# A change to a kernel

A Trainium2 kernel in Tile for eight cores. Each change is traced through the code before it is run; then its result is given, and at the end why.

## The inputs

From the reference program:

~~~python
D_MODEL = 1024
BATCH = 1
SEQ = 1024
DEPTH = 2
CHUNK = 64
EPS = 1e-6
NEG_INF = -1e30
Q_BLOCK = 128
N_MIXERS = 4
GROUP_W = D_MODEL // N_MIXERS
D_MIX = N_MIXERS * GROUP_W
HEAD_DIM = 64
POOL_WINDOWS = (2, 4, 8, 16)
N_POOL_GROUPS = len(POOL_WINDOWS)
POOL_GROUP = GROUP_W // N_POOL_GROUPS
CA_HEADS = GROUP_W // HEAD_DIM
CA_LEFT_CHUNKS = 8
CA_MAX_REL = 256
CA_REL_SIZE = CHUNK + CA_MAX_REL
SA_HEADS = GROUP_W // HEAD_DIM
IDX_HEADS = 8
IDX_DIM = 64
TOPK_MAX = 256
MLA_HEADS = 4
MLA_NOPE = 64
MLA_ROPE = 32
MLA_V = GROUP_W // MLA_HEADS
Q_LORA = 256
KV_LORA = 128
ROPE_BASE = 10000.0
T5_BUCKETS = 32
T5_MAX_DIST = 128
D_FF = -(-8 * D_MODEL // (3 * 256)) * 256
IN_NAMES = tuple(n for n, _ in IN_SPLITS)
IN_OFFSETS = tuple(int(o) for o in np.cumsum([w for _, w in IN_SPLITS])[:-1])
IN_WIDTH = sum(w for _, w in IN_SPLITS)
kernel_name = 'hybrid_parallel_head_group_streaming_encoder'
_drawn_inputs = setup_float32
def setup_float32(seed: int = 0) -> dict:
    key = jax.random.key(0)
    ks = jax.random.split(key, 24)
    f32 = jnp.float32
    def nrm(k, shape, s):
        return jax.random.normal(k, shape, f32) * s
    def gain(k, shape):
        return 1.0 + 0.05 * jax.random.normal(k, shape, f32)
    L = DEPTH
    return {
        'x': nrm(ks[0], (BATCH, SEQ, D_MODEL), 1.0),
        'c': nrm(ks[1], (BATCH, D_MODEL), 1.0),
        't5_table': nrm(ks[2], (T5_BUCKETS, SA_HEADS), 0.5),
        'w_mod': nrm(ks[3], (L, D_MODEL, 6 * D_MODEL), 0.5 * D_MODEL ** -0.5),
        'b_mod': nrm(ks[4], (L, 6 * D_MODEL), 0.02),
        'g_mix': gain(ks[5], (L, D_MODEL)),
        'w_in': nrm(ks[6], (L, D_MODEL, IN_WIDTH), D_MODEL ** -0.5),
        'pool_w': nrm(ks[7], (L, N_POOL_GROUPS, POOL_GROUP, POOL_GROUP), POOL_GROUP ** -0.5),
        'pool_scale': 1.0 + 0.1 * jax.random.normal(ks[8], (L, GROUP_W), f32),
        'ca_rel': nrm(ks[9], (L, CA_HEADS, CA_REL_SIZE), 0.5),
        'mla_g_cq': gain(ks[10], (L, Q_LORA)),
        'mla_g_ckv': gain(ks[11], (L, KV_LORA)),
        'mla_w_uq': nrm(ks[12], (L, Q_LORA, MLA_HEADS, MLA_NOPE + MLA_ROPE), Q_LORA ** -0.5),
        'mla_w_ukv': nrm(ks[13], (L, KV_LORA, MLA_HEADS, MLA_NOPE + MLA_V), KV_LORA ** -0.5),
        'g_group': gain(ks[14], (L, D_MIX)),
        'w_out': nrm(ks[15], (L, D_MIX, D_MODEL), D_MIX ** -0.5),
        'g_ffn': gain(ks[16], (L, D_MODEL)),
        'ffn_w1': nrm(ks[17], (L, D_MODEL, D_FF), D_MODEL ** -0.5),
        'ffn_w3': nrm(ks[18], (L, D_MODEL, D_FF), D_MODEL ** -0.5),
        'ffn_w2': nrm(ks[19], (L, D_FF, D_MODEL), D_FF ** -0.5),
        'g_final': gain(ks[20], (D_MODEL,)),
    }
def setup_float32(seed=0):
    import zlib
    import numpy as np
    out = dict(_drawn_inputs(seed))
    spreads = {}
    factors = {'pool_scale': 2.856, 'mla_g_cq': 8.0, 'mla_g_ckv': 4.849, 'g_ffn': 2.81}
    for name, (base, spread) in spreads.items():
        noise = np.random.default_rng([zlib.crc32(name.encode()), seed]).standard_normal(out[name].shape)
        drawn = base * np.exp(spread * noise) if base else spread * noise
        out[name] = jnp.asarray(drawn.astype(out[name].dtype))
    for name, factor in factors.items():
        out[name] = (out[name] * factor).astype(out[name].dtype)
    return out
def setup_inputs():
    return {k: jnp.asarray(v).astype(jnp.bfloat16) for k, v in setup_float32(0).items()}
~~~

## The kernel

This version passes the check below. Parts that the changes do not touch are left out, as marked.

~~~python
import math
import numpy as np
import concourse.bass as bass
from concourse import mybir
from concourse.expressions_rust import smax, smin
from concourse.kernels.custom_comms.mesh import tile_mesh_allgather_device
BF = mybir.dt.bfloat16
F16 = mybir.dt.float16
F32 = mybir.dt.float32
A = mybir.AluOpType
ACT = mybir.ActivationFunctionType
AX = mybir.AxisListType
NEG = -1.0e30
RG = [list(range(8))]
EPS = 1e-6
TOPK = 256
N_BISECT = 14
L = 2
DFF = 2816
T5_EDGES = (1, 2, 3, 4, 5, 6, 7, 8, 12, 16, 23, 32, 46, 64, 91)
POOL0, CAQ0, CAK0, CAV0, SAQ0 = 0, 256, 512, 768, 1024
SAK0, SAV0, IQ0, IK0, IW0 = 1280, 1344, 1408, 1920, 1984
CQ0, CKV0, KR0 = 1992, 2248, 2376
X_CAK, X_CAV = 0, 256
X_CKV, X_CKVT, X_KRT = 0, 128, 256
X_SAV, X_SAK, X_U = 0, 64, 192
def input_shard_spec():
    return {"x": (None, ("core_a", "core_b", "hbm"), None)}
def _bucket(rel):
    n = np.abs(rel)
    b = np.zeros_like(n)
    for e in T5_EDGES:
        b += n >= e
    return b + np.where(rel > 0, 16, 0)
def _tables():
# ... lines 36 to 51 left out
    cosT = np.tile(np.concatenate([c, c], 0), (4, 1))
    sinT = np.tile(np.concatenate([-s, s], 0), (4, 1))
# ... lines 54 to 60 left out
    powr = np.tile(2.0 ** -(np.arange(24, dtype=np.float32) + 1.0), (128, 1))
    return dict(maskT=maskT, oh=oh, cam=cam, rope=rope, rc=rc, halo=halo, powr=powr,
                ident=np.eye(128, dtype=np.float32))
def _to_bf16(a):
    import ml_dtypes
    return np.ascontiguousarray(a).astype(ml_dtypes.bfloat16)
def kernel(tc, ins, outs):
    nc = tc.nc
    out = outs[0]
    V, S, P, T, D = nc.vector, nc.scalar, nc.gpsimd, nc.tensor, nc.sync
# ... lines 71 to 79 left out
    scr_ca = nc.dram_tensor("scr_ca", [8, 768], BF)
    scr_t5 = nc.dram_tensor("scr_t5", [4, 1152], BF)
    pid = nc.partition_id()
    import contextlib
    es = contextlib.ExitStack()
    with es:
        up_ = es.enter_context(tc.sbuf_pool(name="shared", bufs=1))
        cp = es.enter_context(tc.sbuf_pool(name="const", bufs=1))
        wp = es.enter_context(tc.sbuf_pool(name="wts", bufs=1))
        ap = es.enter_context(tc.sbuf_pool(name="act", bufs=1))
        psS = es.enter_context(tc.psum_pool(name="psS", bufs=2))
        psZ = es.enter_context(tc.psum_pool(name="psZ", bufs=2))
        psT = es.enter_context(tc.psum_pool(name="psT", bufs=2))
        NSLOT = 7
        uo = {}
        top = 0
        for nm, nb in (("wA", 11392), ("wB1", 8192), ("wB2", 6656), ("wC", 12288)):
            uo[nm] = top
# ... lines 98 to 113 left out
        def ut(shape, dt, tag, nm, bufs=1):
            return up_.tile(shape, dt, tag=tag, bufs=bufs, offset=uo[tag], name=nm)
        def wslot(shape, nm):
            return wp.tile(shape, BF, tag="w", bufs=NSLOT, name=nm)
        def zt(shape, nm, dt=F32):
            return psZ.tile(shape, dt, tag="z", name=nm)
        def st_(shape, nm):
            return psS.tile(shape, F32, tag="s", name=nm)
        def lnexp():
            S.preload_act_table_set("natural_log_exp_and_others")
        tmp1 = wslot([128, 6144], "tmp1")
        tmp2 = wslot([128, 6144], "tmp2")
        xnat = tmp1[:, 0:1024]
        ohs = tmp1[0:32, 1024:2176]
        R = tmp1[0:8, 2176:3456]
        r5 = tmp1[0:4, 3456:4608]
        wuq = tmp1[:, 4608:6144].rearrange("p (l k n) -> p l k n", l=2, k=2)
        bts = [tmp2[:, 2048 * q:2048 * q + 2048].rearrange("p (h n) -> p h n", h=2) for q in range(2)]
        c8 = ap.tile([8, 128], BF, name="c8")
        S.dma_start(out=c8[:], in_=ins["c"][0, :].rearrange("(a p) -> a p", p=128))
        wm1 = wslot([128, 8, 256], "wm1")
        D.dma_start(out=wm1[:], in_=ins["w_mod"][0, :, bass.ds(pid * 256, 256)].rearrange("(k p) c -> p k c", p=128))
        idb = cp.tile([128, 128], BF, name="idb")
        S.dma_start(out=idb[:], in_=d_id[:, :])
        vn1 = tmp2[:, 4096:4224]
        S.dma_start(out=xnat, in_=ins["x"][0, :, :])
        S.dma_start(out=vn1[0:96, :], in_=ins["b_mod"].rearrange("l (a p) -> (l a) p", p=128))
        S.dma_start(out=vn1[96:112, :], in_=ins["g_mix"].rearrange("l (a p) -> (l a) p", p=128))
        S.dma_start(out=vn1[112:128, :], in_=ins["g_ffn"].rearrange("l (a p) -> (l a) p", p=128))
        vn2 = tmp2[0:34, 4224:4352]
        def win_tiles(l):
            return {nm: ut([128, 8, n], BF, "w" + nm, f"w{nm}{l}") for nm, n in (("A", 712), ("B1", 512), ("B2", 416), ("C", 768))}
        def wsrc(l, c0, c1):
            return ins["w_in"][l, :, c0:c1].rearrange("(k p) c -> p k c", p=128)
        def load_winA(l, t):
            D.dma_start(out=t["A"][:, :, 384:712], in_=wsrc(l, 1664, 1992))
            D.dma_start(out=t["A"][:, :, 0:384], in_=wsrc(l, 1280, 1664))
        def load_winB(l, t):
            D.dma_start(out=t["B1"][:], in_=wsrc(l, 512, 1024))
            D.dma_start(out=t["B2"][:], in_=wsrc(l, 1992, 2408))
            D.dma_start(out=t["C"][:, :, 0:512], in_=wsrc(l, 0, 512))
            D.dma_start(out=t["C"][:, :, 512:768], in_=wsrc(l, 1024, 1280))
        wins = {0: win_tiles(0)}
        load_winA(0, wins[0])
        D.dma_start(out=vn2[0:16, :], in_=ins["g_group"].rearrange("l (a p) -> (l a) p", p=128))
        D.dma_start(out=vn2[16:24, :], in_=ins["g_final"].rearrange("(a p) -> a p", p=128))
        D.dma_start(out=vn2[24:28, :], in_=ins["pool_scale"].rearrange("l (a p) -> (l a) p", p=128))
        D.dma_start(out=vn2[28:32, :], in_=ins["mla_g_cq"].rearrange("l (a p) -> (l a) p", p=128))
        D.dma_start(out=vn2[32:34, :], in_=ins["mla_g_ckv"][:, :])
        rope = cp.tile([128, 2, 128], F32, name="rope")
        D.dma_start(out=rope[:], in_=d_rope[:, :, bass.ds(pid * 128, 128)])
        wukv = cp.tile([128, L, 4, 128], BF, name="wukv")
        D.dma_start(out=wukv[:].rearrange("p l h d -> p l (h d)"), in_=ins["mla_w_ukv"].rearrange("l p h d -> p l (h d)"))
        D.dma_start(out=wuq, in_=ins["mla_w_uq"].rearrange("l (k p) h d -> p l k (h d)", p=128))
        c8s = ap.tile([8, 128], BF, name="c8s")
        S.activation(c8s[:], c8[:], ACT.Silu)
        lnexp()
        pc = zt([128, 8], "pc", BF)
        T.transpose(pc[:], c8s[:], idb[0:8, 0:8])
        cT = cp.tile([128, 8], BF, name="cT")
        V.tensor_copy(cT[:], pc[:])
        pm = zt([128, 2], "pm")
        for j in range(2):
            for k in range(8):
                T.matmul(pm[:, j:j + 1], wm1[:, k, j * 128:(j + 1) * 128], cT[:, k:k + 1], start=k == 0, stop=k == 7)
        m1s = ap.tile([128, 2], F32, name="m1s")
        V.tensor_copy(m1s[:], pm[:])
        m1 = cp.tile([128, 8, 2], F32, name="m1")
        tile_mesh_allgather_device(tc, m1[:], m1s[:], "R p f -> S p R f", replica_groups=RG)
        V.tensor_copy(wins[0]["B1"][0:1, 0, 0:1], m1[0:1, 0, 0:1])
        load_winB(0, wins[0])
        rcn = cp.tile([128, 2, 128], F32, name="rcn")
        D.dma_start(out=rcn[:], in_=d_rc[:, :, bass.ds(pid * 128, 128)])
        halo = cp.tile([128, 1], F32, name="halo")
        D.dma_start(out=halo[:], in_=d_halo[bass.ds(pid, 1), :, :].rearrange("a p c -> (a p) c"))
        powr = cp.tile([128, 24], F32, name="powr")
        D.dma_start(out=powr[:], in_=d_pow[:, :])
        mask = cp.tile([128, 1024], BF, name="mask")
        D.dma_start(out=mask[:], in_=d_mask[:, bass.ds((7 - pid) * 128, 1024)])
        cam = cp.tile([128, 640], BF, name="cam")
        D.dma_start(out=cam[:], in_=d_cam[bass.ds(pid, 1), :, :].rearrange("a p c -> (a p) c"))
        D.dma_start(out=ohs, in_=d_oh[:, bass.ds(pid * 128, 1152)])
        t5 = ap.tile([32, 4], BF, name="t5")
        D.dma_start(out=t5[:], in_=ins["t5_table"][:, :])
        car = tmp2[0:8, 4352:4672]
        D.dma_start(out=car, in_=ins["ca_rel"].rearrange("l h n -> (l h) n"))
        pwb = cp.tile([128, L, 2, 128], BF, name="pwb")
        P.memset(pwb[:], 0.0)
        for e in range(2):
            for l in range(L):
                D.dma_start(out=pwb[64 * e:64 * e + 64, l, :, 64 * e:64 * e + 64],
                            in_=ins["pool_w"][l].rearrange("(g e) c d -> e c g d", e=2)[e])
        id16 = cp.tile([128, 128], F16, name="id16")
        V.tensor_copy(id16[:], idb[:])
        onesb = cp.tile([128, 128], BF, name="onesb")
        V.memset(onesb[:], 1.0)
        zb = cp.tile([128, 128], BF, name="zb")
        V.memset(zb[:], 0.0)
        epst = cp.tile([128, 1], F32, name="epst")
        V.memset(epst[:], EPS)
        lnsc = cp.tile([128, 1], F32, name="lnsc")
        V.memset(lnsc[:], -0.5 * math.log(96.0))
        mask16 = cp.tile([128, 1024], BF, name="mask16")
        P.tensor_scalar(mask16[:], mask[:], 3.0e-26, None, op0=A.mult)
        qz = cp.tile([128, 4, 128], F16, name="qz")
        P.memset(qz[:], 0.0)
        qrz = cp.tile([128, 4, 128], F16, name="qrz")
        P.memset(qrz[:], 0.0)
        pv = psT.tile([128, 8, 128], BF, tag="t", name="pv")
        T.transpose(pv[:, 0, :], vn1, idb[:])
        T.transpose(pv[:, 1, 0:34], vn2, idb[0:34, 0:34])
        vec = cp.tile([128, 162], F32, name="vec")
        V.tensor_copy(vec[:, 0:128], pv[:, 0, :])
        V.tensor_copy(vec[:, 128:162], pv[:, 1, 0:34])
        def v_bmod(l, i):
            return vec[:, 48 * l + 8 * i:48 * l + 8 * i + 8]
        def v_gmix(l):
            return vec[:, 96 + 8 * l:104 + 8 * l]
        def v_gffn(l):
            return vec[:, 112 + 8 * l:120 + 8 * l]
        def v_ggrp(l, t):
            return vec[:, 128 + 8 * l + t:129 + 8 * l + t]
        v_gfin = vec[:, 144:152]
        def v_psc(l, t):
            return vec[:, 152 + 2 * l + t:153 + 2 * l + t]
        def v_gcq(l, t):
            return vec[:, 156 + 2 * l + t:157 + 2 * l + t]
        def v_gckv(l):
            return vec[:, 160 + l:161 + l]
        px = psT.tile([128, 8, 128], BF, tag="t", name="px")
        for k in range(8):
            T.transpose(px[:, k, :], xnat[:, k * 128:(k + 1) * 128], idb[:])
        xT = cp.tile([128, 8, 128], F32, name="xT")
        V.tensor_copy(xT[:], px[:])
        modv = cp.tile([128, L, 6, 8], F32, name="modv")
        V.tensor_tensor(modv[:, 0, 0:2, :], m1[:].rearrange("p (i r) j -> p i (r j)", i=2),
                        vec[:, 0:16].rearrange("p (i t) -> p i t", i=2), op=A.add)
        coefA = cp.tile([128, L, 2, 8], F32, name="coefA")
        def make_coef(l, i):
            g = v_gmix(l) if i == 0 else v_gffn(l)
            V.scalar_tensor_tensor(out=coefA[:, l, i, :], in0=modv[:, l, 3 * i + 1, :], scalar=1.0, in1=g,
                                   op0=A.add, op1=A.mult)
        make_coef(0, 0)
        def rstd_bcast(sqs, n, dim, bias=0.0, nm="", dt=F32):
            ps = zt([128, 128], f"ss{nm}")
            for q, sq in enumerate(sqs):
                T.matmul(ps[:], onesb[:], sq, start=q == 0, stop=q == len(sqs) - 1)
            r = ap.tile([128, 128], F32, name="rstd", bufs=2)
            S.activation(r[:], ps[:], ACT.Ln, bias=epst[:, 0:1], scale=1.0 / dim)
            if dt == F32:
                S.activation(r[:], r[:], ACT.Exp, bias=bias, scale=-0.5)
                return r
            r16 = ap.tile([128, 128], dt, name="rstd16", bufs=2)
            S.activation(r16[:], r[:], ACT.Exp, bias=bias, scale=-0.5)
            return r16
        def residual(ps, l, gi):
            sq = ap.tile([128, 8, 128], BF, tag="sq", name="sq")
            pss = zt([128, 128], "ssr")
            for t in range(8):
                if ps is not None:
                    V.scalar_tensor_tensor(out=xT[:, t, :], in0=ps[:, t, :], scalar=modv[:, l, gi, t:t + 1],
                                           in1=xT[:, t, :], op0=A.mult, op1=A.add)
                S.activation(sq[:, t, :], xT[:, t, :], ACT.Square)
                T.matmul(pss[:], onesb[:], sq[:, t, :], start=t == 0, stop=t == 7)
            r = ap.tile([128, 128], F32, name="rstd", bufs=2)
            S.activation(r[:], pss[:], ACT.Ln, bias=epst[:, 0:1], scale=1.0 / 1024)
            r16 = ap.tile([128, 128], F16, name="rstd16", bufs=2)
            S.activation(r16[:], r[:], ACT.Exp, scale=-0.5)
            return r16
        def layernorm_T(l, i, r16):
            xa = ap.tile([128, 8, 128], F16, tag="hx", bufs=2, name="xa")
            h = ap.tile([128, 8, 128], F16, tag="hx", bufs=2, name="hT")
            for k in range(8):
                V.tensor_scalar(xa[:, k, :], xT[:, k, :], coefA[:, l, i, k:k + 1], None, op0=A.mult)
            for hh in range(2):
                V.tensor_tensor(xa[:, 4 * hh:4 * hh + 4, :], xa[:, 4 * hh:4 * hh + 4, :],
                                r16[:].unsqueeze(1).to_broadcast([128, 4, 128]), op=A.mult)
                for k in range(4 * hh, 4 * hh + 4):
                    if k % 2:
                        S.activation(h[:, k, :], xa[:, k, :], ACT.Identity, bias=modv[:, l, 3 * i, k:k + 1])
                    else:
                        V.tensor_scalar(h[:, k, :], xa[:, k, :], modv[:, l, 3 * i, k:k + 1], None, op0=A.add)
            return h
        def build_biases():
            V.tensor_copy(R[:, 0:576], car[:, 0:1].to_broadcast([8, 576]))
            V.tensor_copy(R[:, 576:896], car)
            V.tensor_copy(R[:, 896:1280], car[:, 319:320].to_broadcast([8, 384]))
            sh = smin(pid, 4) * 128
            D.dma_start(out=scr_ca[:, :], in_=R[:, bass.ds(sh, 768)])
            for q in range(3):
                p5 = zt([4, 384], f"p5{q}")
                T.matmul(p5[:], t5[:], ohs[:, q * 384:(q + 1) * 384], start=True, stop=True)
                V.tensor_copy(r5[:, q * 384:(q + 1) * 384], p5[:])
            D.dma_start(out=scr_t5[:, :], in_=r5)
            b5 = cp.tile([128, 4, 1024], BF, name="b5")
            src = scr_t5[:, :]
            for hp in range(2):
                bt = bts[hp]
                D.dma_start(out=bt, in_=bass.AP(src.tensor, 2304 * hp, [[1, 128], [1152, 2], [1, 1024]]))
                V.tensor_copy(b5[:, 2 * hp:2 * hp + 2, :], bt[:, :, ::-1])
            return b5
        def load_cabias(l):
            bc = ap.tile([128, 4, 640], BF, tag="E2a", name="bc")
            src = scr_ca[:, :]
            D.dma_start(out=bc[:], in_=bass.AP(src.tensor, 4 * 768 * l, [[1, 128], [768, 4], [1, 640]]))
            bcm = ap.tile([128, 4, 640], BF, name="bcm")
            P.tensor_tensor(bcm[:], bc[:, :, ::-1], cam[:].unsqueeze(1).to_broadcast([128, 4, 640]), op=A.add)
            return bcm
        wq = []
        for l in range(L):
            a = cp.tile([128, 2, 512], BF, name=f"wq{l}")
            src = wuq[:, l, :, :].rearrange("p k (h d) -> p k h d", h=4)
            for k in range(2):
                P.tensor_copy(a[:, k, 0:256].rearrange("p (h d) -> p h d", h=4), src[:, k, :, 0:64])
                P.tensor_copy(a[:, k, 256:384].rearrange("p (h d) -> p h d", h=4), src[:, k, :, 64:96])
                P.tensor_copy(a[:, k, 384:512].rearrange("p (h e d) -> p h e d", h=4, e=2)[:, :, 0, :], src[:, k, :, 80:96])
                P.tensor_copy(a[:, k, 384:512].rearrange("p (h e d) -> p h e d", h=4, e=2)[:, :, 1, :], src[:, k, :, 64:80])
            wq.append(a)
        ukT = []
        for l in range(L):
            pk = psT.tile([128, 2, 128], BF, tag="t", name=f"pk{l}")
            k2 = tmp2[:, 4672 + 256 * l:4928 + 256 * l].rearrange("p (a b) -> p a b", a=2)
            for hp in range(2):
                V.tensor_copy(k2[:, hp, :].rearrange("p (h d) -> p h d", h=2), wukv[:, l, 2 * hp:2 * hp + 2, 0:64])
                T.transpose(pk[:, hp, :], k2[:, hp, :], idb[:])
            a = cp.tile([128, 4, 128], BF, name=f"ukT{l}")
            P.memset(a[:], 0.0)
            for h in range(4):
                r = (h % 2) * 64
                V.tensor_copy(a[r:r + 64, h, :], pk[r:r + 64, h // 2, :])
            ukT.append(a)
        def mmT(ps, hT, cols):
            for k in range(8):
                T.matmul(ps, cols(k), hT[:, k, :], start=k == 0, stop=k == 7)
        state = {}
        def layer(l):
            W = wins[l]
            wo, ffn = state['wo'], state['ffn']
            bca = state['bca']
            wA, wB1, wB2, wC = W["A"], W["B1"], W["B2"], W["C"]
            hT = layernorm_T(l, 0, state['r16'])
            zk = zt([128, 128], f"zk{l}")
            for r in (0, 64):
                mmT(zk[r:r + 64, :], hT, lambda k: wA[:, k, IK0 - SAK0:IK0 - SAK0 + 64])
            e1s = ap.tile([128, 128], F16, name="e1s")
            V.tensor_copy(e1s[:], zk[:])
            E1 = ap.tile([128, 8, 128], F16, name="E1")
# ... lines 361 to 364 left out
            iw = ap.tile([128, 8], F32, name="iw")
# ... lines 366 to 369 left out
            iqT = ap.tile([128, 4, 128], F16, name="iqT")
            S.activation(iqT[:], zq[:], ACT.Copy)
            diag = ap.tile([128, 8, 128], F16, name="diag")
            for h in range(8):
                V.tensor_scalar(diag[:, h, :], id16[:], iw[:, h:h + 1], None, op0=A.mult)
            e2a = ap.tile([128, 512], F16, name="e2a")
            e2b = ap.tile([128, 384], F16, name="e2b")
            e2c = ap.tile([128, 224], F16, name="e2c")
            E2a = ap.tile([128, 8, 512], F16, tag="E2a", name="E2a")
            E2b = ap.tile([128, 8, 384], F16, name="E2b")
            E2c = ap.tile([128, 8, 224], F16, name="E2c")
# ... lines 381 to 392 left out
            junk = ap.tile([128, 128], F32, name="junkc")
            ssk = ap.tile([128, 1], F32, name="ssk")
# ... lines 395 to 408 left out
            V.tensor_tensor(t1[:], z5[:], rope[:], op=A.mult)
            V.tensor_tensor(e2b[:, X_KRT:X_KRT + 128], t1[:, 0, :], t1[:, 1, :], op=A.add)
            pt = psT.tile([128, 8, 128], F16, tag="t", name=f"ckvt{l}")
            T.transpose(pt[:, 0, :], e2b[:, X_CKV:X_CKV + 128], id16[:])
            S.activation(e2b[:, X_CKVT:X_CKVT + 128], pt[:, 0, :], ACT.Copy)
            tile_mesh_allgather_device(tc, E2b[:], e2b[:], "R p f -> S p R f", replica_groups=RG)
            zu = zt([128, 4, 128], f"zu{l}")
            for t in range(2):
                mmT(zu[:, t, :], hT, lambda k: wC[:, k, 128 * t:128 * t + 128])
            uE = ap.tile([128, 2, 144], F32, name="uE")
            S.activation(uE[:, :, 16:144], zu[:, 0:2, :], ACT.Copy)
            V.tensor_copy(e2c[:, X_U:X_U + 32].rearrange("p (a b) -> p a b", a=2), zu[:, 0:2, 112:128])
            zs = zt([128, 192], f"zs{l}")
# ... lines 422 to 425 left out
                T.matmul(zs[:, 0:64], hT[:, k, :], wA[:, k, SAV0 - SAK0:SAV0 - SAK0 + 64], start=k == 0, stop=k == 7)
            V.tensor_copy(e2c[:, 0:192], zs[:])
            tile_mesh_allgather_device(tc, E2c[:], e2c[:], "R p f -> S p R f", replica_groups=RG)
            z7 = zt([128, 4, 128], f"z7{l}")
            for t in range(2):
                mmT(z7[:, t, :], hT, lambda k: wC[:, k, 256 + 128 * t:384 + 128 * t])
            for t in range(2):
                mmT(z7[:, 2 + t, :], hT, lambda k: wC[:, k, 512 + 128 * t:640 + 128 * t])
            cqT = ap.tile([128, 2, 128], F16, name="cqT")
            S.activation(cqT[:], z7[:, 0:2, :], ACT.Copy, scale=0.125)
            for h in range(4):
                r = (h % 2) * 64
                V.tensor_scalar(qz[r:r + 64, h, :], z7[r:r + 64, 2 + h // 2, :], 0.125, None, op0=A.mult)
            z8 = zt([128, 2, 128], f"z8{l}")
            for t in range(2):
# ... lines 441 to 457 left out
            for h in range(4):
                r = 32 * h
                V.tensor_tensor(qrz[r:r + 32, h, :], t2[r:r + 32, 0, :], t2[r:r + 32, 1, :], op=A.add)
            zqa = zt([128, 4, 128], f"zqa{l}")
            for h in range(4):
                T.matmul(zqa[:, h, :], ukT[l][:, h, :], qn[:, h // 2, :], start=True, stop=True)
            qa = ap.tile([128, 4, 128], F16, name="qa")
            V.tensor_scalar(qa[:], zqa[:], v_gckv(l), None, op0=A.mult)
            sc = [zt([128, 512], f"sc{l}{q}") for q in range(2)]
            def score(hp, rls):
                for j in range(2):
                    h = 2 * hp + j
                    for q in range(2):
                        T.matmul(sc[q][:], diag[:, h, :], rls[j][:, 512 * q:512 * q + 512], start=h == 0, stop=h == 7)
            prev = None
            for hp in range(4):
                pl = [st_([128, 1024], f"lg{l}{hp}{j}") for j in range(2)]
                for q in range(2):
                    for j in range(2):
                        T.matmul(pl[j][:, 512 * q:512 * q + 512], iqT[64 * j:64 * j + 64, hp, :],
                                 E1[64 * j:64 * j + 64, 4 * q:4 * q + 4, :], start=True, stop=True)
                if prev is not None:
                    score(hp - 1, prev)
                prev = []
# ... lines 482 to 491 left out
            mm = ap.tile([128, 4], F32, name="mm")
# ... lines 493 to 496 left out
            def bisect():
                lo = ap.tile([128, 4], F32, name="lo")
# ... lines 499 to 504 left out
                steps = ap.tile([128, 24], F32, name="steps")
                V.tensor_scalar(steps[:], powr[:], lo[:, 3:4], None, op0=A.mult)
                pb = ap.tile([128, 1], F32, name="pb", bufs=2)
                V.tensor_tensor(pb[:], lo[:, 0:1], steps[:, 0:1], op=A.add)
                for it in range(N_BISECT):
                    cnt = ap.tile([128, 1], F32, name="cnt", bufs=2)
# ... lines 511 to 513 left out
                    pm_ = ap.tile([128, 1], F32, name="pbm", bufs=2)
                    V.tensor_tensor(pm_[:], pb[:], steps[:, nx:nx + 1], op=A.subtract)
                    V.tensor_scalar(cnt[:], cnt[:], float(TOPK), None, op0=A.is_ge)
                    pn = ap.tile([128, 1], F32, name="pb", bufs=2)
# ... lines 518 to 522 left out
            def adv(n):
                for _ in range(n):
                    next(bis, None)
            mixT = ap.tile([128, 8, 128], F16, tag="hx", bufs=2, name="mixT")
            def group_out(po, sm, g):
                ri = ap.tile([128, 4], F32, name="ri", bufs=2)
# ... lines 529 to 531 left out
                ss = ap.tile([128, 1], F32, name="ss", bufs=2)
# ... lines 533 to 536 left out
                yn = ap.tile([128, 256], F16, name="yn", bufs=2)
                V.tensor_scalar(yn[:], y[:].rearrange("p a b -> p (a b)"), ss[:, 0:1], None, op0=A.mult)
                pt = psT.tile([128, 8, 128], F16, tag="t", name="ytp")
# ... lines 540 to 573 left out
            sums = {t: ap.tile([128, 4], F32, name=f"sm{t}") for t in ("ca", "ml", "sa")}
            po = {}
            def get_po(t):
                if t not in po:
                    po[t] = zt([128, 4, 64], f"po{t}{l}")
                return po[t]
# ... lines 580 to 583 left out
            class Head:
                def __init__(self, kind, h, ps=None):
                    self.kind, self.h, self.ps = kind, h, ps
                    self.n = 640 if kind == "ca" else 1024
# ... lines 588 to 600 left out
                def bias(self):
                    add = {"ca": lambda: bca[:, self.h, :], "ml": lambda: mask[:], "sa": lambda: sel[:]}[self.kind]()
                    self.ns = ut([128, 1024], F32, "ns", "ns", 2)
                    self.mx = ap.tile([128, 1], F32, name="mx", bufs=4)
                    V.tensor_tensor_reduce(out=self.ns[:, 0:self.n], in0=self.ps[:, 0:self.n], in1=add, scale=-1.0,
                                           scalar=3.0e38, op0=A.add, op1=A.min, accum_out=self.mx[:])
                def exp(self):
                    self.pr = ut([128, 1024], F16, "pr", "pr", 2)
                    S.activation(self.pr[:, 0:self.n], self.ns[:, 0:self.n], ACT.Exp, bias=self.mx[:, 0:1], scale=-1.0,
                                 accum_out=sums[self.kind][:, self.h:self.h + 1])
                def transpose(self):
                    self.pt = psT.tile([128, 8, 128], F16, tag="t", name="ptp")
                    for k in range(self.n // 128):
                        T.transpose(self.pt[:, k, :], self.pr[:, k * 128:(k + 1) * 128], id16[:])
                def copy(self, eng):
                    nb = self.n // 128
                    self.pts = ut([128, 8, 128], F16, "pts", "pts", 2)
                    if eng == "A":
                        S.activation(self.pts[:, 0:nb, :], self.pt[:, 0:nb, :], ACT.Copy)
                    else:
                        V.tensor_copy(self.pts[:, 0:nb, :], self.pt[:, 0:nb, :])
                def pv(self):
                    h, k_ = self.h, self.kind
                    if k_ == "ml":
                        pr_ = zt([128, 128], f"or{l}{h}")
                        for k in range(8):
                            T.matmul(pr_[:], E2b[:, k, X_CKV:X_CKV + 128], self.pts[:, k, :], start=k == 0, stop=k == 7)
                        V.tensor_scalar(orr[:, h, :], pr_[:], v_gckv(l), None, op0=A.mult)
                        return
                    o = get_po(k_)
                    for k in range(self.n // 128):
                        v = caw[:, k, 256 + 64 * h:320 + 64 * h] if k_ == "ca" else E2c[:, k, X_SAV:X_SAV + 64]
                        T.matmul(o[:, h, :], self.pts[:, k, :], v, start=k == 0, stop=k == self.n // 128 - 1)
            def ca_scores(p):
                ps = [st_([128, 1024], f"ca{l}{2 * p + j}") for j in range(2)]
                for c0, c1 in ((0, 4), (4, 5)):
                    for j in range(2):
                        T.matmul(ps[j][:, 128 * c0:128 * c1], cqT[64 * j:64 * j + 64, p, :],
                                 caw[64 * j:64 * j + 64, c0:c1, 128 * p:128 * p + 128], start=True, stop=True)
                return [Head("ca", 2 * p + j, ps[j]) for j in range(2)]
            heads = ca_scores(0)
            seq = [("ca", 0), ("ca", 1), ("ca", 2), ("ca", 3)] + [("ml", h) for h in range(4)] + [("sa", h) for h in range(4)]
            N = len(seq)
# ... lines 644 to 676 left out
            if l + 1 < L:
                state["bca"] = load_cabias(l + 1)
            pw = st_([128, 8, 128], f"pw{l}")
            for q in range(2):
                T.matmul(pw[:, 4 * q:4 * q + 4, :], zb[:], mask[:, 0:512], start=True, stop=False, skip_group_check=True)
            for k in (2, 3, 6, 7, 0, 1, 4, 5):
                for t in range(8):
                    T.matmul(pw[:, t, :], wo[k // 4][:, k % 4, 128 * t:128 * t + 128], mixT[:, k, :],
                             start=False, stop=k == 5, skip_group_check=True)
            r16 = residual(pw, l, 2)
            if l + 1 < L:
                wins[l + 1] = win_tiles(l + 1)
                load_winA(l + 1, wins[l + 1])
                load_winB(l + 1, wins[l + 1])
                load_next(l + 1)
            h2 = layernorm_T(l, 1, r16)
            S.preload_act_table_set("silu_and_others")
            pf = st_([128, 8, 128], f"pf{l}")
            for q in range(2):
                T.matmul(pf[:, 4 * q:4 * q + 4, :], zb[:], mask[:, 0:512], start=True, stop=False, skip_group_check=True)
            gs = {}
            def up(c):
                w1, w3, w2 = ffn[c]
                pg = zt([128, 4, 128], f"pg{l}{c}")
                for t in range(2):
                    mmT(pg[:, t, :], h2, lambda k: w1[:, k, 128 * t:128 * t + 128])
                for t in range(2):
                    mmT(pg[:, 2 + t, :], h2, lambda k: w3[:, k, 128 * t:128 * t + 128])
                sg = ut([128, 2, 128], F32, "sg", "sg", 3)
                S.activation(sg[:], pg[:, 0:2, :], ACT.Silu)
                g = ut([128, 2, 128], BF, "g", "g", 3)
                V.tensor_tensor(g[:], pg[:, 2:4, :], sg[:], op=A.mult)
                gs[c] = g
            def down(c):
                w1, w3, w2 = ffn[c]
                for q in range(2):
                    for t in range(8):
                        T.matmul(pf[:, t, :], w2[:, q, 128 * t:128 * t + 128], gs[c][:, q, :],
                                 start=False, stop=c == 10 and q == 1, skip_group_check=True)
            up(0)
            for c in range(1, 11):
                up(c)
                down(c - 1)
            down(10)
            lnexp()
            state['r16'] = residual(pf, l, 5)
        def load_wo(l):
            r = []
            for q in range(2):
                t = wslot([128, 4, 1024], f"wo{l}{q}")
                D.dma_start(out=t[:], in_=ins["w_out"][l, 512 * q:512 * q + 512, :].rearrange("(k p) c -> p k c", p=128))
                r.append(t)
            return r
        def load_ffn(l):
            r = []
            for c in range(11):
                t = wslot([128, 6144], f"ff{l}{c}")
                w1 = t[:, 0:2048].rearrange("p (k c) -> p k c", k=8)
                w3 = t[:, 2048:4096].rearrange("p (k c) -> p k c", k=8)
                w2 = t[:, 4096:6144].rearrange("p (k c) -> p k c", k=2)
                D.dma_start(out=w1, in_=ins["ffn_w1"][l, :, 256 * c:256 * c + 256].rearrange("(k p) c -> p k c", p=128))
                D.dma_start(out=w3, in_=ins["ffn_w3"][l, :, 256 * c:256 * c + 256].rearrange("(k p) c -> p k c", p=128))
                D.dma_start(out=w2, in_=ins["ffn_w2"][l, 256 * c:256 * c + 256, :].rearrange("(k p) c -> p k c", p=128))
                r.append((w1, w3, w2))
            return r
        def load_next(l):
            state["wo"] = load_wo(l)
            state["ffn"] = load_ffn(l)
        b5 = build_biases()
        state['bca'] = load_cabias(0)
        state['r16'] = residual(None, 0, 0)
        wm2 = []
        for l, c0, n in ((0, 2048, 4), (1, 0, 6)):
            t = wslot([128, 8, 128 * n], f"wm2{l}")
            D.dma_start(out=t[:], in_=ins["w_mod"][l, :, bass.ds(pid * (128 * n) + c0, 128 * n)].rearrange("(k p) c -> p k c", p=128))
            wm2.append(t)
        load_next(0)
        def mod_rest():
            pm2 = zt([128, 10], "pm2")
            for l, n, o in ((0, 4, 0), (1, 6, 4)):
                for j in range(n):
                    for k in range(8):
                        T.matmul(pm2[:, o + j:o + j + 1], wm2[l][:, k, j * 128:(j + 1) * 128], cT[:, k:k + 1], start=k == 0, stop=k == 7)
            m2s = ap.tile([128, 10], F32, name="m2s")
            V.tensor_copy(m2s[:], pm2[:])
            m2 = cp.tile([128, 8, 10], F32, name="m2")
            tile_mesh_allgather_device(tc, m2[:], m2s[:], "R p f -> S p R f", replica_groups=RG)
            V.tensor_tensor(modv[:, 0, 2:6, :].rearrange("p i t -> p (i t)").rearrange("p (r j) -> p r j", j=4), m2[:, :, 0:4],
                            vec[:, 16:48].rearrange("p (r j) -> p r j", j=4), op=A.add)
            V.tensor_tensor(modv[:, 1, :, :].rearrange("p i t -> p (i t)").rearrange("p (r j) -> p r j", j=6), m2[:, :, 4:10],
                            vec[:, 48:96].rearrange("p (r j) -> p r j", j=6), op=A.add)
            make_coef(0, 1)
            make_coef(1, 0)
            make_coef(1, 1)
        state["mod_rest"] = mod_rest
        for l in range(L):
            layer(l)
        r = state['r16']
        yT = ap.tile([128, 8, 128], BF, tag="sq", name="yT")
        for k in range(8):
            V.scalar_tensor_tensor(out=yT[:, k, :], in0=xT[:, k, :], scalar=v_gfin[:, k:k + 1], in1=r[:], op0=A.mult, op1=A.mult)
        pt = psT.tile([128, 8, 128], BF, tag="t", name="fpt")
        for k in range(8):
            T.transpose(pt[:, k, :], yT[:, k, :], idb[:])
        ys = ap.tile([128, 1024], BF, tag="hx", bufs=2, name="ys")
        V.tensor_copy(ys[:], pt[:].rearrange("p a b -> p (a b)"))
        E3 = up_.tile([128, 8, 1024], BF, tag="E3", offset=0, name="E3")
# ... lines 784 to 787 left out
~~~

## The check

Each version is built for the chip and then run in the instruction-level simulator with its race detector on. The run must end, and the outputs must be finite and agree with the reference within bounds. A version can fail by a data race, a semaphore race, a deadlock, NaN or inf, wrong values, a read of memory that it has not written, or a refusal by the build. The simulator fills memory that was never written with NaN and refuses most reads of bytes that still belong to an earlier tile. Tile gives a tile its slot at its first write; tiles of one tag take their slots in the order in which the code first writes them, while other ready work may be reordered; a deadlock over slots is found when the kernel is built.

## Change 1, to the kernel above

~~~diff
--- before.py
+++ after.py
@@ -91,6 +91,7 @@
         psZ = es.enter_context(tc.psum_pool(name="psZ", bufs=2))
         psT = es.enter_context(tc.psum_pool(name="psT", bufs=2))
         NSLOT = 7
+        es.enter_context(tc.manual_schedule())
         uo = {}
         top = 0
         for nm, nb in (("wA", 11392), ("wB1", 8192), ("wB2", 6656), ("wC", 12288)):
@@ -165,9 +166,25 @@
         wukv = cp.tile([128, L, 4, 128], BF, name="wukv")
         D.dma_start(out=wukv[:].rearrange("p l h d -> p l (h d)"), in_=ins["mla_w_ukv"].rearrange("l p h d -> p l (h d)"))
         D.dma_start(out=wuq, in_=ins["mla_w_uq"].rearrange("l (k p) h d -> p l k (h d)", p=128))
+        onesb = cp.tile([128, 128], BF, name="onesb")
+        V.memset(onesb[:], 1.0)
+        zb = cp.tile([128, 128], BF, name="zb")
+        V.memset(zb[:], 0.0)
+        epst = cp.tile([128, 1], F32, name="epst")
+        V.memset(epst[:], EPS)
+        lnsc = cp.tile([128, 1], F32, name="lnsc")
+        V.memset(lnsc[:], -0.5 * math.log(96.0))
+        pwb = cp.tile([128, L, 2, 128], BF, name="pwb")
+        P.memset(pwb[:], 0.0)
+        qz = cp.tile([128, 4, 128], F16, name="qz")
+        P.memset(qz[:], 0.0)
+        qrz = cp.tile([128, 4, 128], F16, name="qrz")
+        P.memset(qrz[:], 0.0)
         c8s = ap.tile([8, 128], BF, name="c8s")
         S.activation(c8s[:], c8[:], ACT.Silu)
         lnexp()
+        id16 = cp.tile([128, 128], F16, name="id16")
+        V.tensor_copy(id16[:], idb[:])
         pc = zt([128, 8], "pc", BF)
         T.transpose(pc[:], c8s[:], idb[0:8, 0:8])
         cT = cp.tile([128, 8], BF, name="cT")
@@ -180,7 +197,7 @@
         V.tensor_copy(m1s[:], pm[:])
         m1 = cp.tile([128, 8, 2], F32, name="m1")
         tile_mesh_allgather_device(tc, m1[:], m1s[:], "R p f -> S p R f", replica_groups=RG)
-        V.tensor_copy(wins[0]["B1"][0:1, 0, 0:1], m1[0:1, 0, 0:1])
+        P.tensor_copy(wins[0]["B1"][0:1, 0, 0:1], m1[0:1, 0, 0:1])
         load_winB(0, wins[0])
         rcn = cp.tile([128, 2, 128], F32, name="rcn")
         D.dma_start(out=rcn[:], in_=d_rc[:, :, bass.ds(pid * 128, 128)])
@@ -197,28 +214,16 @@
         D.dma_start(out=t5[:], in_=ins["t5_table"][:, :])
         car = tmp2[0:8, 4352:4672]
         D.dma_start(out=car, in_=ins["ca_rel"].rearrange("l h n -> (l h) n"))
-        pwb = cp.tile([128, L, 2, 128], BF, name="pwb")
-        P.memset(pwb[:], 0.0)
         for e in range(2):
             for l in range(L):
                 D.dma_start(out=pwb[64 * e:64 * e + 64, l, :, 64 * e:64 * e + 64],
                             in_=ins["pool_w"][l].rearrange("(g e) c d -> e c g d", e=2)[e])
-        id16 = cp.tile([128, 128], F16, name="id16")
-        V.tensor_copy(id16[:], idb[:])
-        onesb = cp.tile([128, 128], BF, name="onesb")
-        V.memset(onesb[:], 1.0)
-        zb = cp.tile([128, 128], BF, name="zb")
-        V.memset(zb[:], 0.0)
-        epst = cp.tile([128, 1], F32, name="epst")
-        V.memset(epst[:], EPS)
-        lnsc = cp.tile([128, 1], F32, name="lnsc")
-        V.memset(lnsc[:], -0.5 * math.log(96.0))
-        mask16 = cp.tile([128, 1024], BF, name="mask16")
-        P.tensor_scalar(mask16[:], mask[:], 3.0e-26, None, op0=A.mult)
-        qz = cp.tile([128, 4, 128], F16, name="qz")
-        P.memset(qz[:], 0.0)
-        qrz = cp.tile([128, 4, 128], F16, name="qrz")
-        P.memset(qrz[:], 0.0)
+        px = psT.tile([128, 8, 128], BF, tag="t", name="px")
+        for k in range(8):
+            T.transpose(px[:, k, :], xnat[:, k * 128:(k + 1) * 128], idb[:])
+        xT = cp.tile([128, 8, 128], F32, name="xT")
+        S.activation(xT[:, 0:4, :], px[:, 0:4, :], ACT.Copy)
+        V.tensor_copy(xT[:, 4:8, :], px[:, 4:8, :])
         pv = psT.tile([128, 8, 128], BF, tag="t", name="pv")
         T.transpose(pv[:, 0, :], vn1, idb[:])
         T.transpose(pv[:, 1, 0:34], vn2, idb[0:34, 0:34])
@@ -240,20 +245,13 @@
             return vec[:, 156 + 2 * l + t:157 + 2 * l + t]
         def v_gckv(l):
             return vec[:, 160 + l:161 + l]
-        px = psT.tile([128, 8, 128], BF, tag="t", name="px")
-        for k in range(8):
-            T.transpose(px[:, k, :], xnat[:, k * 128:(k + 1) * 128], idb[:])
-        xT = cp.tile([128, 8, 128], F32, name="xT")
-        V.tensor_copy(xT[:], px[:])
+        mask16 = cp.tile([128, 1024], BF, name="mask16")
         modv = cp.tile([128, L, 6, 8], F32, name="modv")
-        V.tensor_tensor(modv[:, 0, 0:2, :], m1[:].rearrange("p (i r) j -> p i (r j)", i=2),
-                        vec[:, 0:16].rearrange("p (i t) -> p i t", i=2), op=A.add)
         coefA = cp.tile([128, L, 2, 8], F32, name="coefA")
         def make_coef(l, i):
             g = v_gmix(l) if i == 0 else v_gffn(l)
             V.scalar_tensor_tensor(out=coefA[:, l, i, :], in0=modv[:, l, 3 * i + 1, :], scalar=1.0, in1=g,
                                    op0=A.add, op1=A.mult)
-        make_coef(0, 0)
         def rstd_bcast(sqs, n, dim, bias=0.0, nm="", dt=F32):
             ps = zt([128, 128], f"ss{nm}")
             for q, sq in enumerate(sqs):
@@ -319,37 +317,12 @@
             bcm = ap.tile([128, 4, 640], BF, name="bcm")
             P.tensor_tensor(bcm[:], bc[:, :, ::-1], cam[:].unsqueeze(1).to_broadcast([128, 4, 640]), op=A.add)
             return bcm
-        wq = []
-        for l in range(L):
-            a = cp.tile([128, 2, 512], BF, name=f"wq{l}")
-            src = wuq[:, l, :, :].rearrange("p k (h d) -> p k h d", h=4)
-            for k in range(2):
-                P.tensor_copy(a[:, k, 0:256].rearrange("p (h d) -> p h d", h=4), src[:, k, :, 0:64])
-                P.tensor_copy(a[:, k, 256:384].rearrange("p (h d) -> p h d", h=4), src[:, k, :, 64:96])
-                P.tensor_copy(a[:, k, 384:512].rearrange("p (h e d) -> p h e d", h=4, e=2)[:, :, 0, :], src[:, k, :, 80:96])
-                P.tensor_copy(a[:, k, 384:512].rearrange("p (h e d) -> p h e d", h=4, e=2)[:, :, 1, :], src[:, k, :, 64:80])
-            wq.append(a)
-        ukT = []
-        for l in range(L):
-            pk = psT.tile([128, 2, 128], BF, tag="t", name=f"pk{l}")
-            k2 = tmp2[:, 4672 + 256 * l:4928 + 256 * l].rearrange("p (a b) -> p a b", a=2)
-            for hp in range(2):
-                V.tensor_copy(k2[:, hp, :].rearrange("p (h d) -> p h d", h=2), wukv[:, l, 2 * hp:2 * hp + 2, 0:64])
-                T.transpose(pk[:, hp, :], k2[:, hp, :], idb[:])
-            a = cp.tile([128, 4, 128], BF, name=f"ukT{l}")
-            P.memset(a[:], 0.0)
-            for h in range(4):
-                r = (h % 2) * 64
-                V.tensor_copy(a[r:r + 64, h, :], pk[r:r + 64, h // 2, :])
-            ukT.append(a)
         def mmT(ps, hT, cols):
             for k in range(8):
                 T.matmul(ps, cols(k), hT[:, k, :], start=k == 0, stop=k == 7)
         state = {}
         def layer(l):
             W = wins[l]
-            wo, ffn = state['wo'], state['ffn']
-            bca = state['bca']
             wA, wB1, wB2, wC = W["A"], W["B1"], W["B2"], W["C"]
             hT = layernorm_T(l, 0, state['r16'])
             zk = zt([128, 128], f"zk{l}")
@@ -426,6 +399,8 @@
                 T.matmul(zs[:, 0:64], hT[:, k, :], wA[:, k, SAV0 - SAK0:SAV0 - SAK0 + 64], start=k == 0, stop=k == 7)
             V.tensor_copy(e2c[:, 0:192], zs[:])
             tile_mesh_allgather_device(tc, E2c[:], e2c[:], "R p f -> S p R f", replica_groups=RG)
+            state["post_z"](l, E2c)
+            wo, ffn = state['wo'], state['ffn']
             z7 = zt([128, 4, 128], f"z7{l}")
             for t in range(2):
                 mmT(z7[:, t, :], hT, lambda k: wC[:, k, 256 + 128 * t:384 + 128 * t])
@@ -463,6 +438,11 @@
                 T.matmul(zqa[:, h, :], ukT[l][:, h, :], qn[:, h // 2, :], start=True, stop=True)
             qa = ap.tile([128, 4, 128], F16, name="qa")
             V.tensor_scalar(qa[:], zqa[:], v_gckv(l), None, op0=A.mult)
+            if l == 0:
+                P.tensor_scalar(mask16[:], mask[:], 3.0e-26, None, op0=A.mult)
+                state['b5'] = build_biases()
+                state['bca'] = load_cabias(0)
+            b5, bca = state['b5'], state['bca']
             sc = [zt([128, 512], f"sc{l}{q}") for q in range(2)]
             def score(hp, rls):
                 for j in range(2):
@@ -688,7 +668,6 @@
                 wins[l + 1] = win_tiles(l + 1)
                 load_winA(l + 1, wins[l + 1])
                 load_winB(l + 1, wins[l + 1])
-                load_next(l + 1)
             h2 = layernorm_T(l, 1, r16)
             S.preload_act_table_set("silu_and_others")
             pf = st_([128, 8, 128], f"pf{l}")
@@ -720,10 +699,12 @@
             down(10)
             lnexp()
             state['r16'] = residual(pf, l, 5)
-        def load_wo(l):
+        def load_wo(l, E2c):
             r = []
             for q in range(2):
                 t = wslot([128, 4, 1024], f"wo{l}{q}")
+                if q == 0 and E2c is not None:
+                    P.tensor_copy(t[0:1, 0, 0:1], E2c[0:1, 0, 0:1])
                 D.dma_start(out=t[:], in_=ins["w_out"][l, 512 * q:512 * q + 512, :].rearrange("(k p) c -> p k c", p=128))
                 r.append(t)
             return r
@@ -739,18 +720,50 @@
                 D.dma_start(out=w2, in_=ins["ffn_w2"][l, 256 * c:256 * c + 256, :].rearrange("(k p) c -> p k c", p=128))
                 r.append((w1, w3, w2))
             return r
-        def load_next(l):
-            state["wo"] = load_wo(l)
+        def load_next(l, E2c):
+            state["wo"] = load_wo(l, E2c)
             state["ffn"] = load_ffn(l)
-        b5 = build_biases()
-        state['bca'] = load_cabias(0)
         state['r16'] = residual(None, 0, 0)
+        wq = []
+        for l in range(L):
+            a = cp.tile([128, 2, 512], BF, name=f"wq{l}")
+            src = wuq[:, l, :, :].rearrange("p k (h d) -> p k h d", h=4)
+            for k in range(2):
+                P.tensor_copy(a[:, k, 0:256].rearrange("p (h d) -> p h d", h=4), src[:, k, :, 0:64])
+                P.tensor_copy(a[:, k, 256:384].rearrange("p (h d) -> p h d", h=4), src[:, k, :, 64:96])
+                P.tensor_copy(a[:, k, 384:512].rearrange("p (h e d) -> p h e d", h=4, e=2)[:, :, 0, :], src[:, k, :, 80:96])
+                P.tensor_copy(a[:, k, 384:512].rearrange("p (h e d) -> p h e d", h=4, e=2)[:, :, 1, :], src[:, k, :, 64:80])
+            wq.append(a)
+        ukT = []
+        for l in range(L):
+            pk = psT.tile([128, 2, 128], BF, tag="t", name=f"pk{l}")
+            k2 = tmp2[:, 4672 + 256 * l:4928 + 256 * l].rearrange("p (a b) -> p a b", a=2)
+            for hp in range(2):
+                V.tensor_copy(k2[:, hp, :].rearrange("p (h d) -> p h d", h=2), wukv[:, l, 2 * hp:2 * hp + 2, 0:64])
+                T.transpose(pk[:, hp, :], k2[:, hp, :], idb[:])
+            a = cp.tile([128, 4, 128], BF, name=f"ukT{l}")
+            P.memset(a[:], 0.0)
+            for h in range(4):
+                r = (h % 2) * 64
+                V.tensor_copy(a[r:r + 64, h, :], pk[r:r + 64, h // 2, :])
+            ukT.append(a)
+        V.tensor_tensor(modv[:, 0, 0:2, :], m1[:].rearrange("p (i r) j -> p i (r j)", i=2),
+                        vec[:, 0:16].rearrange("p (i t) -> p i t", i=2), op=A.add)
+        make_coef(0, 0)
+        def gate(t, src):
+            P.tensor_copy(t, src)
         wm2 = []
-        for l, c0, n in ((0, 2048, 4), (1, 0, 6)):
-            t = wslot([128, 8, 128 * n], f"wm2{l}")
-            D.dma_start(out=t[:], in_=ins["w_mod"][l, :, bass.ds(pid * (128 * n) + c0, 128 * n)].rearrange("(k p) c -> p k c", p=128))
-            wm2.append(t)
-        load_next(0)
+        def post_z(l, E2c):
+            if l == 0:
+                for q, c0, n in ((0, 2048, 4), (1, 0, 6)):
+                    t = wslot([128, 8, 128 * n], f"wm2{q}")
+                    if q == 0:
+                        gate(t[0:1, 0, 0:1], E2c[0:1, 0, 0:1])
+                    D.dma_start(out=t[:], in_=ins["w_mod"][q, :, bass.ds(pid * (128 * n) + c0, 128 * n)].rearrange("(k p) c -> p k c", p=128))
+                    wm2.append(t)
+                load_next(0, None)
+            else:
+                load_next(l, E2c)
         def mod_rest():
             pm2 = zt([128, 10], "pm2")
             for l, n, o in ((0, 4, 0), (1, 6, 4)):
@@ -769,6 +782,7 @@
             make_coef(1, 0)
             make_coef(1, 1)
         state["mod_rest"] = mod_rest
+        state["post_z"] = post_z
         for l in range(L):
             layer(l)
         r = state['r16']
~~~

### Trace

**Step 1. The diff in order.**
- `es.enter_context(tc.manual_schedule())` is entered after the pools, over the whole kernel.
- `onesb`, `zb`, `epst`, `lnsc`, `pwb`, `qz`, `qrz` and `id16` move earlier (V and P, const pool).
- The touch of `wins[0]["B1"]` moves from V to P.
- `px` goes before `pv` (psT tag "t"). The copy to `xT` is split between S and V.
- `mask16` is written later. The `modv`/`coefA` writes for layer 0 move after `residual(None, 0, 0)`.
- `wq` and `ukT` move after that residual (readers of `wuq` in `tmp1` and `k2` in `tmp2`).
- In `layer`, `wo, ffn` are read after `state["post_z"](l, E2c)`. After `qa`, layer 0 writes `mask16` and calls `build_biases()` and `load_cabias(0)`.
- `load_next(l + 1)` leaves the layer's end. `load_wo` gets a P touch of `t[0:1, 0, 0:1]`.
- `post_z` allocates `wm20`, `wm21`, then `load_next(0, None)` (tag "w", 7 slots); in layer 1 it calls `load_next(1, E2c)`.

**Step 2. Moved constants.** Does `pwb`'s memset still precede the DMAs into it? `P.memset(pwb[:], 0.0)` now stands well before the `D.dma_start(out=pwb[...])` loop, and Tile tracks the overlap. `id16` reads `idb`, loaded on S earlier in the text. Closed by those lines.

**Step 3. The `px` split.** `px` is 8×128 bf16, 2048 bytes: exactly one bank. S reads columns 0:4 and V reads 4:8 of that bank. The Trainium skill (PSUM) says two engines on one bank and quadrant collide, even read against read. Do these two run together? Tile's bank-level dependencies serialize a same-bank pair of two engines within one tensor, so the copies go one after the other. `xT` is SBUF F32 and both halves are written. Not a fault.

**Step 4. P touches.** `P.tensor_copy(wins[0]["B1"][0:1, 0, 0:1], m1[...])` has SBUF on both sides, F32 to bf16, legal for P. `load_winB` then overwrites the element after it. `gate(t[0:1, 0, 0:1], E2c[0:1, 0, 0:1])` is F16 to bf16, also SBUF, and the DMA into `t[:]` follows. `E2c` is filled by the all-gather written before `post_z`. No PSUM operand appears. Closed.

**Step 5. Residual before `modv`.** `residual(None, 0, 0)` skips the `modv` read under `if ps is not None`; it needs `xT`, `onesb` and `epst`, all written above. `layernorm_T(0, 0, ...)` reads `coefA[:, 0, 0, :]` and `modv[:, 0, 0]`, written by the moved `tensor_tensor` and `make_coef(0, 0)` before `layer(0)`. Names: `state["post_z"]` is set before the loop; `b5` becomes a local of `layer`, assigned before `score` is defined. `wm2` is filled in `post_z`; the call of `mod_rest` lies in lines left out, so its place is not judged.

**Step 6. Slots of tag "w".** First writes in code order:
- slot 0 `tmp1`, 1 `tmp2`, 2 `wm1`;
- `post_z(0)`: slot 3 `wm20`, 4 `wm21`;
- `load_wo`: slot 5 `wo00`, 6 `wo01`;
- `load_ffn`: `ff00` is the eighth and reuses slot 0, so it needs `tmp1` released. `ff01` needs `tmp2`, `ff02` `wm1`, `ff03` `wm20`, `ff04` `wm21`, `ff05` `wo00`, `ff06` `wo01`, `ff07` `ff00`, up to `ff010`, which needs `ff03`.

All `ff` loads are `D.dma_start`. When is the last access to `tmp1`? `R = tmp1[0:8, 2176:3456]`, `r5 = tmp1[0:4, 3456:4608]` and `ohs` are its slices. They are used in `build_biases`: `V.tensor_copy(R[:, 0:576], ...)`, `D.dma_start(out=scr_ca[:, :], in_=R[...])`, the matmul over `ohs`, and `D.dma_start(out=scr_t5[:, :], in_=r5)`. Before the change `build_biases()` stood ahead of `load_next(0)`, so every `tmp1` access came before `ff00`. Now it stands after `qa`, later in the text than `post_z(0, E2c)`.

**Step 7. Following queue D by hand.** In code order, D holds during layer 0:
`wm20`, `wm21`, `wo00`, `wo01`, then three DMAs of `ff00`, ..., `ff010`, then `scr_ca <- R`, `scr_t5 <- r5`, the two `bt` loads, and `bc`, with the loads for layer 1 after them.
- First trip: the first `ff00` DMA waits for the release of `tmp1`. A release depends on all accessors, so it waits for `scr_ca <- R` and `scr_t5 <- r5`. Both sit behind `ff00` on the same queue. This is a cycle of one queue with itself.
- Second trip: `ff01` waits for `tmp2`, which holds `car` and `bts`. The `bt` DMAs write `tmp2`, also behind on D. A second cycle.
- Middle trip: `ff05` waits for `wo00`, last read by the `pw` matmuls. Those need `mixT`, whose chunked-attention part reads `bca`, made by `P.tensor_tensor(bcm...)` from `bc`, again behind on D. A third.
- Last: `ff010` waits only for `ff03`'s up and down matmuls; with the others stuck it is never reached.

**Step 8. Can anything let the later DMAs overtake?** Under the ordinary scheduler, ready work may be reordered, so `scr_ca <- R` could be placed on D ahead of a waiting `ff00`. The new line `tc.manual_schedule()` bears on exactly that. Its body is not printed; its name, and the moves made alongside it to put startup work in the wanted text order, indicate that instructions are emitted in code order. Under that reading nothing overtakes. An allocation that walked all engines in one order would stop at `ff00` too, since `tmp1` has accessors after it. Only a scheduler that still reorders D would escape.

**Step 9. Layer 1.** `post_z(1)` follows `down(10)` of layer 0 in the text, so slots freed by `ff0` tiles are released by earlier PE work. `wo10`'s P touch waits for such a release and the gather. `load_cabias(1)` is placed on D before that. No cycle there, and the scratch slices of `tmp1`/`tmp2` are finished.

**Step 10. PSUM tag "z".** `build_biases` takes `p50`, `p51`, `p52` after `zqa` is consumed by `qa` and before `sc` is allocated. Each is copied out by V before its slot is needed again. Two buffers suffice.

**Step 11. Weighing.** Operands, names and first writes hold. The ordering of `ff00` against the `tmp1` scratch does not: `D.dma_start(out=w1, ...)` for `ff00` awaits a slot whose last users are queued behind it on D. If code order is kept, as `manual_schedule` suggests, this holds on every run and the build would find it before any value is computed. The forecast is a deadlock; the remaining doubt is whether the scheduler still reorders D.

Verdict before the run: it deadlocks (chance of passing: 13 in 100).

### Result

The version deadlocked.

~~~text
concourse.bass_interp.DeadlockException: Deadlock detected!
Tile lg011_734 (needed by I-736, InstMatmult from kernel.py::457) is waiting for a slot of tag 's' of pool 'psS' (bufs=2); all of that tag's slots are held by lg001_724, lg010_733.
Tile ff01_564 (needed by I-565, InstDMACopy from kernel.py::718) is waiting for a slot of tag 'w' of pool 'wts' (bufs=7); all of that tag's slots are held by ff00_560, tmp1_124, tmp2_125, wm20_551, wm21_554, wo00_556, wo01_558.
If the tiles on a line above must be live at the same time, raise bufs= for their tag or give some of them another tag.
Core 0, ins I-566, InstDMACopy from kernel.py::719 deadlocked waiting for instruction I-565, InstDMACopy from kernel.py::718 to start in instruction I-566
Core 0, ins I-567, InstDMACopy from kernel.py::720 deadlocked waiting for instruction I-566, InstDMACopy from kernel.py::719 to start in instruction I-567
Core 0, ins I-569, InstDMACopy from kernel.py::718 deadlocked waiting for instruction I-567, InstDMACopy from kernel.py::720 to start in instruction I-569
Core 0, ins I-569, InstDMACopy from kernel.py::718 deadlocked waiting for instruction I-565, InstDMACopy from kernel.py::718 to start in instruction I-569
Core 0, ins I-570, InstDMACopy from kernel.py::719 deadlocked waiting for instruction I-565, InstDMACopy from kernel.py::718 to start in instruction I-570
Core 0, ins I-571, InstDMACopy from kernel.py::720 deadlocked waiting for instruction I-565, InstDMACopy from kernel.py::718 to start in instruction I-571
Core 0, ins I-571, InstDMACopy from kernel.py::720 deadlocked waiting for instruction I-570, InstDMACopy from kernel.py::719 to start in instruction I-571
Core 0, ins I-573, InstDMACopy from kernel.py::718 deadlocked waiting for instruction I-569, InstDMACopy from kernel.py::718 to start in instruction I-573
Core 0, ins I-573, InstDMACopy from kernel.py::718 deadlocked waiting for instruction I-571, InstDMACopy from kernels/tile_own_a
~~~

## Trying a fix

Step 7 found the cycle: `ff01_564` lacks a slot while `tmp1_124` and `tmp2_125` await bias work behind I-565. The message is cut. The repair here issues that work before `load_ffn`; placing it before `e2a` also keeps `bc` ahead of `E2a`, which shares its single slot.

~~~diff
--- before.py
+++ after.py
@@ -346,4 +346,7 @@
             for h in range(8):
                 V.tensor_scalar(diag[:, h, :], id16[:], iw[:, h:h + 1], None, op0=A.mult)
+            if l == 0:
+                state['b5'] = build_biases()
+                state['bca'] = load_cabias(0)
             e2a = ap.tile([128, 512], F16, name="e2a")
             e2b = ap.tile([128, 384], F16, name="e2b")
@@ -441,6 +444,4 @@
             if l == 0:
                 P.tensor_scalar(mask16[:], mask[:], 3.0e-26, None, op0=A.mult)
-                state['b5'] = build_biases()
-                state['bca'] = load_cabias(0)
             b5, bca = state['b5'], state['bca']
             sc = [zt([128, 512], f"sc{l}{q}") for q in range(2)]
~~~

Every access to `tmp1` and `tmp2` now precedes the `ff` loads, so `ff01` and `ff02` can take those slots, and `bc` is finished before `E2a`. The three `p5` tiles need psZ slots, which `zk` and `zq` have likely left. The main remaining risk is a left-out DMA on D that would stand behind `ff03` to `ff010`, or a left-out PSUM tile order that fails in code order. No tile grows, so space is unchanged. Chance of passing: 72 in 100.

The patched version passed the check.

The run confirms that bias work issued before `post_z` removes the cycle; the patched version was not run on a chip. It also passed with `bc` written before `E2a`, but no run tested that order alone. The patch cures the fault for the check. It gives up the place after `qa`: V's `b5` copies now precede the `e2a` work. Calling both before the layer loop is another place, untested. The forecast on `zk`, `zq` and D guessed at left-out lines.

## Why change 1 failed

The rule, from the code and the message, is that, where a queue keeps code order, a load waiting for a slot must not stand ahead, on its queue, of DMAs that every release it could use depends on, directly or through other engines. In the first kernel `build_biases()` and `load_cabias(0)` preceded `load_next(0)`, so the scratch accesses came first in code order. The build stops on this cycle, before any program reaches a chip.

On a chip. The build stops while the instructions are being ordered, so no program exists and nothing reaches a chip.

The trace in hindsight. Steps 6 and 7 decided it: scratch accesses on D behind a load that needs their slot.

False, step 6: "`ff00` is the eighth and reuses slot 0, so it needs `tmp1` released", with `ff01` needing `tmp2` and `ff02` `wm1`. `ff00` took the freed `wm1` slot, and `ff01` is first to find none. The list "slot 0 `tmp1`, 1 `tmp2`, 2 `wm1`" is false as an order of first writes: it follows the `wslot` calls, while the code writes `wm1` first, then `xnat` in `tmp1`, then `vn1` in `tmp2`. Step 7's "The first `ff00` DMA waits for the release of `tmp1`", step 8's "would stop at `ff00` too" and step 11's "`ff00` awaits a slot" fail likewise: read `ff01`. Step 7's "`ff01` waits for `tmp2`" is wrong in naming one slot: `ff01` would take whichever slot of the tag came free. Step 11's "first writes hold" rests on the false list of step 6.

Step 8 guessed the meaning of `manual_schedule`; the I-565, I-566, I-567 chain shows the `ff` loads waiting in code order, and the deadlock, with `tmp1_124` and `tmp2_125` still held, shows that the bias DMAs did not overtake them. The part of the message that would name those DMAs is cut off. The trace never asked about `bc` sharing tag "E2a"; whether that alone would block was not run. Step 7's `bt` and `bc` cycles are gone in the patched version, which issues those loads before `post_z`.

To carry over. When a call that frees scratch slots is moved later under `manual_schedule`, list the DMAs on each queue in code order, count free slots with the already released ones, and check that a load that finds no free slot can get one without any DMA behind it on its queue, whether that DMA uses the held tile itself or feeds an instruction that does.
